# A change to a kernel

A Trainium2 kernel in raw Bass for eight cores. Each change is traced through the code before it is run; then its result is given, and at the end why.

## The inputs

From the reference program:

~~~python
D_MODEL = 1024
BATCH = 1
SEQ = 16384
DEPTH = 1
DEC_BATCH = 2
DEC_SEQ = 8192
PAST_LEN = 128
N_GROUPS = 3
WINDOWS = (128, 512, 2048)
DILATIONS = (1, 4, 16)
HEADS_PER_GROUP = 8
HEAD_DIM = 64
ATTN_WIDTH = HEADS_PER_GROUP * HEAD_DIM
QKV_WIDTH = N_GROUPS * ATTN_WIDTH
CONV_WIDTH = 512
CONV_K = 3
N_BRANCH = 2
IN_WIDTH = 3 * QKV_WIDTH + ATTN_WIDTH + 4 * CONV_WIDTH + N_BRANCH * D_MODEL
RMS_EPS = 1e-6
NEG_BIG = -1e30
kernel_name = "hybrid_dilated_attn_shortconv_encoder"
def setup_inputs(seed: int = 0) -> dict:
    key = jax.random.key(seed)
    ks = jax.random.split(key, 10)
    f32 = jnp.float32
    x_prompt = jax.random.normal(ks[0], (BATCH, SEQ, D_MODEL), f32)
    x_sample = jax.random.normal(ks[1], (DEC_BATCH, DEC_SEQ, D_MODEL), f32)
    norm_g = 1.0 + 0.02 * jax.random.normal(ks[2], (DEPTH, D_MODEL), f32)
    w_in = jax.random.normal(ks[3], (DEPTH, D_MODEL, IN_WIDTH), f32) * D_MODEL ** -0.5
    b_gate = 0.01 * jax.random.normal(ks[4], (DEPTH, N_BRANCH * D_MODEL), f32)
    conv_w = jax.random.normal(ks[5], (DEPTH, CONV_K, CONV_WIDTH), f32) * CONV_K ** -0.5
    w_attn_out = jax.random.normal(ks[6], (DEPTH, ATTN_WIDTH, D_MODEL), f32) * ATTN_WIDTH ** -0.5
    w_conv_out = jax.random.normal(ks[7], (DEPTH, CONV_WIDTH, D_MODEL), f32) * CONV_WIDTH ** -0.5
    w_o = jax.random.normal(ks[8], (DEPTH, D_MODEL, D_MODEL), f32) * D_MODEL ** -0.5
    final_g = 1.0 + 0.02 * jax.random.normal(ks[9], (D_MODEL,), f32)
    return {"x_prompt": x_prompt, "x_sample": x_sample, "norm_g": norm_g, "w_in": w_in,
            "b_gate": b_gate, "conv_w": conv_w, "w_attn_out": w_attn_out,
            "w_conv_out": w_conv_out, "w_o": w_o, "final_g": final_g}
~~~

## The kernel

This version passes the check below. Parts that the changes do not touch are left out, as marked.

~~~python
import numpy as np
import ml_dtypes
import concourse.bass as bass
import concourse.mybir as mybir
from concourse.bass_utils import run_bass_kernel_spmd
F32 = mybir.dt.float32
BF16 = mybir.dt.bfloat16
AF = mybir.ActivationFunctionType
ALU = mybir.AluOpType
NCORES = 8
D = 1024
INW = 9216
TOK_CORE = 4096
NHALF = 2
NOWN = 2048
XROWS = 6144
OWN0 = 1024
EPS = 1e-6
DIL = (1, 4, 16)
C_Q, C_K, C_V, C_ZA, C_HC, C_GB, C_GC, C_ZB, C_G = 0, 1536, 3072, 4608, 5120, 5632, 6144, 6656, 7168
X_BYTES = 84224
NT = XROWS // 128
NWS = 8
EMBED_WAIT = ("pe", "act", "dve", "pool")
VB_T = 192
def _slopes():
    n = 24
    s = 2.0 ** (-8.0 * np.arange(1, n + 1) / n)
    return s.astype(np.float32).reshape(3, 8)
def _etab():
    sl = _slopes()
    out = np.zeros((24, 128, 256), np.float32)
    off = np.arange(128).astype(np.int64)
    for t, base in enumerate((-64, 64)):
        ad = np.abs((off[:, None] + base) - off[None, :])
        valid = ad <= 64
        for g in range(3):
            for h in range(8):
                e = np.exp((-sl[g, h] * DIL[g]) * ad.astype(np.float32)).astype(np.float32)
                out[g * 8 + h, :, t * 128:(t + 1) * 128] = np.where(valid, e, 0.0)
    return out.astype(ml_dtypes.bfloat16)
def _patterns():
    idx = np.arange(128)
    p = np.zeros((128, 2, 64), np.float32)
    p[:, 0, :] = (idx < 64)[:, None]
    p[:, 1, :] = (idx >= 64)[:, None]
    return p.astype(ml_dtypes.bfloat16).reshape(128, 128)
class Res:
    __slots__ = ("ready", "free", "name")
    def __init__(self, name=""):
        self.ready = {}
        self.free = {}
        self.name = name
def _merge(dst, src):
    for k, v in src.items():
        if dst.get(k, 0) < v:
            dst[k] = v
class Eng:
    def __init__(self, name, semname, is_pe=False):
        self.name = name
        self.semname = semname
        self.count = 0
        self.waited = {}
        self.prog = []
        self.is_pe = is_pe
class View:
    def __init__(self, ap2d):
        self.t = ap2d.tensor
        self.off = ap2d.offset
        self.ps = ap2d.ap[0][0]
        self.w = ap2d.ap[1][1]
        self.base = ap2d
    def ap(self, col, dims, p0=0, npart=128):
        return bass.AP(self.t, self.off + p0 * self.ps + col, [[self.ps, npart]] + [list(d) for d in dims])
    def cols(self, c0, n, p0=0, npart=128):
        return self.ap(c0, [[1, n]], p0, npart)
class Builder:
    def __init__(self):
        self.nc = bass.Bass("TRN2", target_bir_lowering=False)
        self.engs = {
            "pe": Eng("pe", "s_pe", True),
            "act": Eng("act", "s_act"),
            "dve": Eng("dve", "s_dve"),
            "pool": Eng("pool", "s_pool"),
            "sp": Eng("sp", "s_sp"),
        }
        self.dma_counts = {}
        self.epoch = {}
        self.semnames = ["s_pe", "s_act", "s_dve", "s_pool"]
# ... lines 90 to 104 left out
    def op(self, eng, fn, reads=(), writes=(), signal=True, noepoch=False):
        E = self.engs[eng]
        wl = self._waits(E, reads, writes, noepoch)
        tok = None
        if signal:
            E.count += 1
            tok = (E.semname, E.count)
        E.prog.append((wl, fn, tok, 1))
        if tok:
            for r in reads:
                if r.free.get(tok[0], 0) < tok[1]:
                    r.free[tok[0]] = tok[1]
            for w in writes:
                if w.ready.get(tok[0], 0) < tok[1]:
                    w.ready[tok[0]] = tok[1]
        return tok
    def pe_group(self, fns, reads=(), writes=()):
        E = self.engs["pe"]
        wl = self._waits(E, reads, writes, False)
        E.count += 1
        tok = (E.semname, E.count)
        n = len(fns)
        for i, fn in enumerate(fns):
            E.prog.append((wl if i == 0 else [], fn, tok if i == n - 1 else None, 1))
        for r in reads:
            if r.free.get(tok[0], 0) < tok[1]:
                r.free[tok[0]] = tok[1]
        for w in writes:
            if w.ready.get(tok[0], 0) < tok[1]:
                w.ready[tok[0]] = tok[1]
        return tok
    def dma(self, queue, semname, out, in_, reads=(), writes=(), noepoch=False):
        E = self.engs[queue]
        wl = self._waits(E, reads, writes, noepoch)
        if semname not in self.dma_counts:
            self.dma_counts[semname] = 0
            self.semnames.append(semname)
        self.dma_counts[semname] += 16
        tok = (semname, self.dma_counts[semname])
        E.prog.append((wl, lambda e: e.dma_start(out=out, in_=in_), tok, 16))
        for r in reads:
            if r.free.get(tok[0], 0) < tok[1]:
                r.free[tok[0]] = tok[1]
        for w in writes:
            if w.ready.get(tok[0], 0) < tok[1]:
                w.ready[tok[0]] = tok[1]
        return tok
    def barrier(self):
        ep = {}
        for k in ("pe", "act", "dve", "pool"):
            E = self.engs[k]
            if E.count:
                ep[E.semname] = E.count
        for s, v in self.dma_counts.items():
            ep[s] = v
        self.epoch = ep
class Buf:
    def __init__(self, view, res):
        self.v = view
        self.r = res
def build_program():
    B = Builder()
    nc = B.nc
    op, pe_group, dma = B.op, B.pe_group, B.dma
    xw = nc.dram_tensor("xw", [XROWS, D], F32, kind="ExternalInput")
    w_in = nc.dram_tensor("w_in", [INW, D], F32, kind="ExternalInput")
    w_ao = nc.dram_tensor("w_ao", [512, D], F32, kind="ExternalInput")
    w_co = nc.dram_tensor("w_co", [512, D], F32, kind="ExternalInput")
    w_o = nc.dram_tensor("w_o", [D, D], F32, kind="ExternalInput")
    gvec = nc.dram_tensor("gvec", [128, D], F32, kind="ExternalInput")
    fgvec = nc.dram_tensor("fgvec", [128, D], F32, kind="ExternalInput")
    cfp_d = nc.dram_tensor("cfp", [128, 32], F32, kind="ExternalInput")
    cbf_d = nc.dram_tensor("cbf", [128, 256], BF16, kind="ExternalInput")
    et_d = nc.dram_tensor("etab", [24 * 128, 256], BF16, kind="ExternalInput")
    y_d = nc.dram_tensor("y", [TOK_CORE, D], F32, kind="ExternalOutput")
    ga_d = nc.dram_tensor("ga_s", [4 * 128, TOK_CORE], BF16)
    gc_d = nc.dram_tensor("gc_s", [4 * 128, TOK_CORE], BF16)
    KOV = (1, 4, 16)
    GORD = (1, 2, 0)
    k_d = [nc.dram_tensor("k_s%d" % g, [128, KOV[g] * 128], BF16) for g in range(3)]
    v2_d = nc.dram_tensor("v2_s", [128, 32 * VB_T], BF16)
    v_d = [nc.dram_tensor("v_s%d" % g, [128, KOV[g] * VB_T], BF16) for g in range(3)]
    import contextlib
    es = contextlib.ExitStack()
    with es:
        def sb(name, shape, dt):
            return es.enter_context(nc.sbuf_tensor(name, shape, dt))
        WT = XROWS
        hnT_t = sb("hnT", [128, 8 * WT], BF16)
        wbf_t = sb("wbf", [128, NWS * 1024], BF16)
        et_t = sb("et", [128, 2 * 1536], BF16)
        X_t = sb("X", [128, X_BYTES // 2], BF16)
        cf_t = sb("cf", [128, 64], F32)
        stat_t = sb("stat", [128, 32], F32)
        cbf_t = sb("cbfs", [128, 256], BF16)
        patt_t = sb("patt", [128, 128], BF16)
        ps_t = es.enter_context(nc.psum_tensor("ps", [128, 4096], F32))
        sem = {}
        dma_sem_names = (["d_w%d" % i for i in range(NWS)] + ["d_cw%d" % i for i in range(8)]
                         + ["d_e0", "d_e1", "d_c", "d_c2", "d_gb", "d_fg", "d_wao", "d_wco", "d_g31", "d_vs20", "d_vs21"]
                         + ["d_xa%d" % i for i in range(6)] + ["d_x3%d" % i for i in range(6)] + ["d_y%d" % i for i in range(6)]
                         + ["d_ks%d" % i for i in range(3)] + ["d_vs%d" % i for i in range(3)]
                         + ["d_kl%d" % i for i in range(2)] + ["d_vl%d" % i for i in range(2)]
                         + ["d_ga%d" % i for i in range(2)] + ["d_gc%d" % i for i in range(2)]
                         + ["d_la%d" % i for i in range(2)] + ["d_lc%d" % i for i in range(2)]
                         + ["d_wo%d" % i for i in range(8)])
        for sname in ["s_pe", "s_act", "s_dve", "s_pool"] + dma_sem_names:
            sem[sname] = es.enter_context(nc.semaphore(sname))
        hnT = View(hnT_t[:])
        wbf = View(wbf_t[:])
        etv = View(et_t[:])
        cf = View(cf_t[:])
        stat = View(stat_t[:])
        patc = View(cbf_t[:, 0:128])
        patt = View(patt_t[:])
        ident = View(cbf_t[:, 128:256])
        XG = [Res("x%d" % i) for i in range((X_BYTES + 127) // 128)]
        def xg(boff, nbytes):
            return XG[boff // 128:(boff + nbytes + 127) // 128]
        def xr(boff, nbytes, dt):
            a = X_t[:, boff // 2:(boff + nbytes) // 2]
            if dt == F32:
                a = a.bitcast(F32)
            return View(a)
        def xb(boff, nbytes, dt):
            return Buf(xr(boff, nbytes, dt), xg(boff, nbytes))
        def bank(b, nb=1):
            return View(ps_t[:, 512 * b:512 * (b + nb)])
        def bank_bf(b):
            return View(ps_t[:, 512 * b:512 * (b + 1)].bitcast(BF16))
        R_bank = [Res("bank%d" % i) for i in range(8)]
        R_h = [Res("h%d" % i) for i in range(NT)]
        R_wbf = [Res() for _ in range(NWS)]
        R_et = [Res(), Res()]
        R_const = Res("const")
        R_cbf = Res()
        R_mh = Res()
        R_stat = [Res() for _ in range(8)]
        R_patt = Res()
        R_gad = [[Res() for _ in range(8)] for _ in range(4)]
        R_gcd = [Res() for _ in range(8)]
        R_kd = [Res() for _ in range(3)]
        R_vd = [Res() for _ in range(3)]
        def hres(a, b):
            return R_h[a // 128:(b - 1) // 128 + 1]
        xa = [xb(4096 * i, 4096, F32) for i in range(6)]
        CWX = 24576
        U_ = [xb(40960 + 2176 * i, 2064, F32) for i in range(4)]
        GZ_ = [xb(49664 + 2176 * i, 2056, F32) for i in range(4)]
        hcs_ = [xb(58368 + 2048 * i, 2048, F32) for i in range(2)]
        sz_ = [xb(62464 + 2048 * i, 2048, F32) for i in range(2)]
        ca_ = xb(66560, 2064, F32)
        gcs_ = [xb(68736 + 1152 * i, 1040, BF16) for i in range(2)]
        gb_ = xb(71040, 4096, F32)
        xn_ = [xb(75136 + 2048 * i, 2048, BF16) for i in range(4)] + [Buf(View(et_t[:, 1536:2560]), [R_et[1]])]
        QT0, KT0, VB0 = 0, 4096, 12288
        qt_ = [xb(24576 * i + QT0, 4096, BF16) for i in range(2)]
        kt_ = [xb(24576 * i + KT0, 8192, BF16) for i in range(2)]
        vb_ = [xb(24576 * i + VB0, 12288, BF16) for i in range(2)]
        vb32_ = [xr(24576 * i + VB0, 12288, F32) for i in range(2)]
        ACC0 = 49152
        acc_ = xb(ACC0, 16384, F32)
        pr_ = [xb(65536 + 2048 * i, 2048, BF16) for i in range(3)]
        rsc_ = [xb(71680 + 2048 * i, 2048, F32) for i in range(2)]
        th_ = [xb(75776 + 2048 * i, 2048, F32) for i in range(2)]
        gst_ = [xb(79872 + 1024 * i, 1024, BF16) for i in range(2)]
        wao_ = xb(0, 8192, BF16)
        wco_ = xb(8192, 8192, BF16)
        GA_ = [xb(16384, 4096, BF16), xb(24576, 4096, BF16)]
        GC_ = [xb(20480, 4096, BF16), xb(28672, 4096, BF16)]
        gx_ = [xb(o_, 2048, BF16) for o_ in (45056, 47104, 34816, 32768, 36864, 38912, 40960, 43008)]
        g31_ = xb(81920, 2048, BF16)
        vst_ = [xb(81920 + 768 * i, 768, BF16) for i in range(2)]
        vst32 = [xr(81920 + 768 * i, 768, F32) for i in range(2)]
        R_v2 = Res()
        vsc = {"i": 0, "pat": None}
        R_jk = Res()
        junk_ = Buf(View(et_t[:, 2048:3072]), [R_jk])
        wo_ = [xb(49152 + 2048 * i, 2048, BF16) for i in range(8)]
        x3_ = [xb(65536 + 4096 * i, 4096, F32) for i in range(4)]
        def hf32(kt):
            a = hnT_t[:, kt * WT + 5120:kt * WT + 6144]
            return View(a.bitcast(F32))
        tga_ = [Buf(hf32(i), [Res()]) for i in range(4)]
        tgc_ = [Buf(hf32(4 + i), [Res()]) for i in range(4)]
        fgV = View(et_t[:, 0:2048].bitcast(F32))
        R_mrg = [[Res() for _ in range(8)] for _ in range(2)]
        def mrg(m, dt_):
            return hnT.cols(dt_ * WT + m * 512, 512)
        CF_HB, CF_CW, CF_FL, CF_BG, CF_MH = 0, 16, 28, 32, 48
        def load_consts():
            op("dve", lambda e: e.memset(cf.cols(CF_MH, 1), -0.5), writes=[R_mh])
            dma("sp", "d_c", View(cbf_t[:]).base, cbf_d.ap(), writes=[R_cbf])
            first[1][LS]()
            dma("sp", "d_gb", gb_.v.base, bass.AP(gvec, 0, [[D, 128], [1, D]]), writes=R_gb)
            dma("sp", "d_c2", cf.cols(CF_CW, 32), cfp_d.ap(), writes=[R_const])
            op("dve", lambda e: e.tensor_scalar(out=cf.cols(CF_HB, 16), in0=cf.cols(CF_BG, 16), scalar1=0.5,
                                                scalar2=None, op0=ALU.mult), reads=[R_const], writes=[R_const])
            for k in range(2):
                op("dve", lambda e, k=k: e.tensor_scalar(out=patt.cols(64 * k, 64), in0=patc.cols(64 * k, 64),
                                                         scalar1=cf.cols(CF_FL + 3 * k, 1), scalar2=1.0,
                                                         op0=ALU.mult, op1=ALU.add), reads=[R_const, R_cbf], writes=[R_patt])
        def wload(sname, dst, col, res, after=()):
            dma("pool", sname, dst, bass.AP(w_in, col * D, [[D, 128], [1, D]]), reads=after, writes=res)
        def unit_blocks(hp, h, g):
            o = g * 512 + hp * 128
            if g < 2 or h:
                return [C_Q + o, C_K + o, C_V + o]
            if hp % 2:
                return [C_Q + o, C_K + o]
            return [C_Q + o, C_K + o, C_V + o, C_V + o + 128]
        wblocks = []
        for hp in range(4):
            for h in range(NHALF):
                for g in GORD:
                    wblocks += unit_blocks(hp, h, g)
                wblocks.append(C_ZA + hp * 128)
        for dt_ in range(4):
            wblocks.append(C_G + dt_ * 128)
            if dt_ < 3:
                wblocks.append(C_G + 1024 + dt_ * 128)
        wst = {"issued": 0, "i": 0}
        def wnext(expect_col):
            i = wst["i"]
            assert wblocks[i] == expect_col, (i, wblocks[i], expect_col)
            assert i < wst["issued"] <= i + NWS
            wst["i"] += 1
            return i % NWS
        def wahead(n):
            upto = min(wst["i"] + n, len(wblocks))
            while wst["issued"] < upto:
                i = wst["issued"]
                s = i % NWS
                wload("d_w%d" % s, wbf.cols(s * 1024, 1024), wblocks[i], [R_wbf[s]])
                wst["issued"] += 1
        def w_slot(s):
            return (lambda kt: wbf.cols(s * 1024 + kt * 128, 128)), [R_wbf[s]]
        def w_buf(b):
            return (lambda kt: b.v.cols(kt * 128, 128)), b.r
        def act_copy(out, in_, reads, writes):
            return op("act", lambda e: e.activation(out=out, in_=in_, func=AF.Copy), reads=reads, writes=writes)
        def dve_copy(out, in_, reads, writes):
            return op("dve", lambda e: e.tensor_copy(out=out, in_=in_), reads=reads, writes=writes)
        def proj_fm(bk, w, t0, n, c0=0):
            wf, wr = w
            bv = bank(bk)
            fns = []
            for kt in range(8):
                fns.append(lambda e, kt=kt: e.matmul(bv.cols(c0, n), lhsT=wf(kt), rhs=hnT.cols(kt * WT + t0, n),
                                                     start=(kt == 0), stop=(kt == 7)))
            return pe_group(fns, reads=wr + hres(t0, t0 + n), writes=[R_bank[bk]])
        stat_ctr = {"i": 0}
        def rms_stat(src, src_res, junk=junk_, eng="pool"):
            k = stat_ctr["i"] % 8
            stat_ctr["i"] += 1
            r = R_stat[k]
            c0 = 3 * k
            op("act", lambda e: e.activation(out=junk.v.base, in_=src, func=AF.Square,
                                             accum_out=stat.cols(c0, 1)),
               reads=src_res, writes=junk.r + [r])
            op(eng, lambda e: e.tensor_scalar(out=stat.cols(c0 + 1, 1), in0=stat.cols(c0, 1), scalar1=1.0 / D,
# ... lines 366 to 370 left out
        def p1_stages(i, ti):
# ... lines 372 to 375 left out
            def L():
                dma("sp", xsem, xt.v.base, bass.AP(xw, ti * 128 * D, [[D, 128], [1, D]]),
                    writes=xt.r)
            def S():
                st["rstd"], st["rs"] = rms_stat(xt.v.base, xt.r, xn)
            def N():
                rstd, rs = st["rstd"], st["rs"]
                op("dve", lambda e: e.scalar_tensor_tensor(out=xn.v.base, in0=xt.v.base, scalar=rstd,
                                                           in1=gb_.v.base, op0=ALU.mult, op1=ALU.mult),
                   reads=xt.r + [rs] + R_gb, writes=xn.r)
            def T():
                pb = bank_bf(bk)
                fns = []
                for kt in range(8):
                    fns.append(lambda e, kt=kt: e.transpose(out=pb.cols(kt * 128, 128),
                                                            in_=xn.v.cols(kt * 128, 128), identity=ident.base))
                pe_group(fns, reads=xn.r + [R_cbf], writes=[R_bank[bk]])
            def E():
                cp = dve_copy if i in (1, 3, 7) else act_copy
                cp(hnT.ap(ti * 128, [[WT, 8], [1, 128]]), bank_bf(bk).ap(0, [[128, 8], [1, 128]]),
                   [R_bank[bk]], [R_h[ti]])
# ... lines 397 to 407 left out
        p1ev.sort(key=lambda x: x[:3])
        p1pos = {"i": 0}
        def p1_until(t):
            while p1pos["i"] < len(p1ev) and p1ev[p1pos["i"]][0] <= t:
                p1ev[p1pos["i"]][3]()
                p1pos["i"] += 1
        cwb = []
        for i in range(16):
            if i < 8:
                cwb.append(("d_w%d" % i, Buf(View(wbf_t[:, i * 1024:(i + 1) * 1024]), [R_wbf[i]])))
            else:
                cwb.append(("d_cw%d" % (i - 8), xb(CWX + 2048 * (i - 8), 2048, BF16)))
        def conv_wload(ct, after=(), js=(0, 1, 2, 3)):
            for j in js:
                c = (C_HC, C_GC, C_ZB, C_GB)[j]
                sname, b = cwb[4 * ct + j]
                wload(sname, b.v.base, c + ct * 128, b.r, after)
        aring = {"i": 0}
        def abank():
            aring["i"] += 1
            return aring["i"] % 6
        cstep = {"i": 0}
        stores = []
        def conv_step(ct, c, mid0=None, mid=None, mid2=None):
            k = cstep["i"] % 2
            cstep["i"] += 1
            w_hc, w_gc, w_zb, w_gb = (w_buf(cwb[4 * ct + j][1]) for j in range(4))
            U, GZ, hcs, sz, ca, gcs = U_[ct], GZ_[ct], hcs_[k], sz_[k], ca_, gcs_[k]
            s = OWN0 + 512 * c
            def edge(tok, ucol):
                be = abank()
                proj_fm(be, w_hc, tok, 1, 0)
                proj_fm(be, w_gc, tok, 1, 1)
                act_copy(hcs.v.cols(0, 1), bank(be).cols(0, 1), [R_bank[be]], hcs.r)
                op("dve", lambda e: e.tensor_tensor(out=U.v.cols(ucol, 1), in0=bank(be).cols(1, 1),
                                                    in1=hcs.v.cols(0, 1), op=ALU.mult),
                   reads=[R_bank[be]] + hcs.r, writes=U.r)
            b_hc, b_gc, b_zb, b_gb = abank(), abank(), abank(), abank()
            proj_fm(b_hc, w_hc, s, 512)
            act_copy(hcs.v.base, bank(b_hc).cols(0, 512), [R_bank[b_hc]], hcs.r)
            proj_fm(b_gc, w_gc, s, 512)
            op("dve", lambda e: e.tensor_tensor(out=U.v.cols(2, 512), in0=bank(b_gc).cols(0, 512), in1=hcs.v.base,
                                                op=ALU.mult), reads=[R_bank[b_gc]] + hcs.r, writes=U.r)
            if mid0 is not None:
                mid0()
            proj_fm(b_zb, w_zb, s, 512)
            op("act", lambda e: e.activation(out=sz.v.base, in_=bank(b_zb).cols(0, 512), func=AF.Silu),
               reads=[R_bank[b_zb]], writes=sz.r)
            if mid is not None:
                mid()
            proj_fm(b_gb, w_gb, s, 512)
            op("dve", lambda e: e.tensor_tensor(out=GZ.v.cols(1, 512), in0=bank(b_gb).cols(0, 512), in1=sz.v.base,
                                                op=ALU.mult), reads=[R_bank[b_gb]] + sz.r, writes=GZ.r)
            if mid2 is not None:
                mid2()
            if c == 0:
                edge(OWN0 - 1, 1)
            if c == 7:
                edge(OWN0 + TOK_CORE, 514)
            a0 = 1 if c == 0 else 0
            n = 513 - a0 if c == 7 else 512 - a0
            cw0, cw1, cw2 = (cf.cols(CF_CW + ct * 3 + k_, 1) for k_ in range(3))
            cav = ca.v.cols(0, n)
            op("dve", lambda e: e.tensor_scalar(out=cav, in0=U.v.cols(a0 + 1, n), scalar1=cw1, scalar2=None, op0=ALU.mult),
               reads=U.r + [R_const], writes=ca.r)
            op("dve", lambda e: e.scalar_tensor_tensor(out=cav, in0=U.v.cols(a0, n), scalar=cw0, in1=cav,
                                                       op0=ALU.mult, op1=ALU.add), reads=U.r + ca.r, writes=ca.r)
            op("dve", lambda e: e.scalar_tensor_tensor(out=cav, in0=U.v.cols(a0 + 2, n), scalar=cw2, in1=cav,
                                                       op0=ALU.mult, op1=ALU.add), reads=U.r + ca.r, writes=ca.r)
            op("dve", lambda e: e.tensor_tensor(out=gcs.v.cols(0, n), in0=cav, in1=GZ.v.cols(a0, n), op=ALU.mult),
               reads=ca.r + GZ.r, writes=gcs.r)
            if c < 7:
                dve_copy(U.v.cols(0, 2), U.v.cols(512, 2), U.r, U.r)
                dve_copy(GZ.v.cols(0, 1), GZ.v.cols(512, 1), GZ.r, GZ.r)
            o0 = 512 * c - 1 + a0
            stores.append(lambda: dma("sp", "d_gc%d" % k, bass.AP(gc_d, ct * 128 * TOK_CORE + o0, [[TOK_CORE, 128], [1, n]]),
                                      gcs.v.cols(0, n), reads=gcs.r, writes=R_gcd[max(c - 1, 0):c + 1]))
        LS, SS, NS, TS, ES = range(5)
        def pipe(events):
            for (st_, i) in events:
                first[i][st_]()
        pipe([(LS, 0)])
        conv_wload(0, (), (0,))
        load_consts()
        pipe([(LS, i) for i in range(2, 6)])
        pipe([(SS, 0), (SS, 1), (NS, 0), (TS, 0)])
        conv_wload(0, (), (1,))
        pipe([(SS, 2), (NS, 1), (TS, 1), (ES, 0)])
        conv_wload(0, (), (2,))
        pipe([(SS, 3), (NS, 2), (TS, 2), (ES, 1)])
        conv_wload(0, (), (3,))
        pipe([(SS, 4), (NS, 3), (TS, 3), (ES, 2), (NS, 4), (ES, 3)])
        pipe([(LS, i) for i in range(6, 9)])
        for i in range(5, 9):
            pipe([(SS, i), (NS, i)])
            if i > 6:
                conv_wload(1, (), ((0, 1), (2, 3))[i - 7])
        conv_wload(2)
        conv_wload(3)
        stepi = 0
        for sc in range(4):
            for ct in range(4):
                for c in (2 * sc, 2 * sc + 1):
                    if stepi == 0:
                        conv_step(ct, c, lambda: pipe([(TS, 4), (TS, 5), (ES, 4), (ES, 5)]),
                                  lambda: pipe([(TS, 6), (TS, 7), (ES, 6), (ES, 7)]),
                                  lambda: pipe([(TS, 8), (ES, 8)]))
                        stepi += 1
                        continue
                    conv_step(ct, c)
                    stepi += 1
                    p1_until(21.5 + (stepi - 8) * 1.3)
                    stores.pop(0)()
                if sc == 3 and ct == 0:
                    wahead(3)
                if sc == 3 and ct == 1:
                    wahead(4)
        stores.pop(0)()
        p1_until(1e9)
        KTN = (17, 20, 32)
        pbank = {"i": 0}
        pb_ring = {"r": (0, 1, 7)}
        def next_pbank():
            pbank["i"] += 1
            r = pb_ring["r"]
            return r[pbank["i"] % len(r)]
        units = [(hp, h, g) for hp in range(4) for h in range(NHALF) for g in GORD]
        def k_start(g, h):
            return OWN0 + NOWN * h - 64 * DIL[g]
        def proj_pieces(u, sq, sk, sv=None, sv2=None):
            hp, h, g = units[u]
            par = u % 2
            d = DIL[g]
            qt, kt, vb = qt_[par], kt_[par], vb_[par]
            nt, nov = KTN[g], KOV[g]
            nload = nov if h else 0
            pieces = []
            def vsub(t0, n):
                return xg(24576 * par + VB0 + t0 * 2 * VB_T, n * 2 * VB_T)
            def ksub(t0, n):
                return xg(24576 * par + KT0 + t0 * 256, n * 256)
            def start_piece():
                if nload:
                    dma("sp", "d_kl%d" % par, kt.v.cols(0, nload * 128), k_d[g].ap(), reads=[R_kd[g]], writes=ksub(0, nload))
                    if g == 2 and hp % 2:
                        dma("sp", "d_vl%d" % par, vb.v.cols(0, nload * VB_T),
                            bass.AP(v2_d, (32 - nload) * VB_T, [[32 * VB_T, 128], [1, nload * VB_T]]),
                            reads=[R_v2], writes=vsub(0, nload))
                    else:
                        dma("sp", "d_vl%d" % par, vb.v.cols(0, nload * VB_T), v_d[g].ap(), reads=[R_vd[g]], writes=vsub(0, nload))
                if sv is None:
                    dma("sp", "d_vl%d" % par, vb.v.cols(0, nt * VB_T),
                        bass.AP(v2_d, 0, [[32 * VB_T, 128], [1, nt * VB_T]]), reads=[R_v2], writes=vsub(0, nt))
                    return
                op("dve", lambda e: e.memset(vb32_[par].ap(32 + nload * VB_T // 2, [[VB_T // 2, nt - nload], [1, 32]]),
                                             1.0019378662109375), writes=vsub(nload, nt - nload))
                e0 = nt - nov if h else 0
                op("dve", lambda e: e.tensor_copy(out=vb.v.ap(64 + VB_T * e0, [[VB_T, nov], [1, 64]]),
                                                  in_=patt.ap(64 * h, [[0, nov], [1, 64]])),
                   reads=[R_patt], writes=vsub(e0, nov))
            def permuted(dst, c, per):
                if g == 0:
                    return dst.v.ap(512 * c, [[1, 512]]), [[1, 512]]
                if g == 1:
                    return (dst.v.ap(128 * c, [[512, 4], [1, 128]]) if per else dst.v.ap(512 * c, [[128, 4], [1, 128]]),
                            [[1, 4], [4, 128]])
                return dst.v.ap(2048 * (c // 4) + 32 * (c % 4), [[128, 16], [1, 32]]), [[1, 16], [16, 32]]
            for c in range(4):
                def qpiece(c=c):
                    bk = next_pbank()
                    proj_fm(bk, w_slot(sq), OWN0 + NOWN * h + 512 * c, 512)
                    o, idims = permuted(qt, c, True)
                    act_copy(o, bank(bk).ap(0, idims), [R_bank[bk]], qt.r)
                pieces.append((512, qpiece))
            pieces.append((0, start_piece))
            ks = k_start(g, h)
            def kpiece(c, n=512):
                def run():
                    bk = next_pbank()
                    off = c if g == 0 else 512 * c
                    proj_fm(bk, w_slot(sk), ks + off, n)
                    if g == 0:
                        o, idims = kt.v.ap(off, [[1, n]]), [[1, n]]
                    else:
                        o, idims = permuted(kt, c, False)
                    act_copy(o, bank(bk).ap(0, idims), [R_bank[bk]], kt.r)
                return run
            def vpiece(t0, n):
                def run():
                    bk = next_pbank()
                    bv = bank(bk)
                    fns = []
                    lo, hi = 10 ** 9, 0
                    wf, wr = w_slot(sv)
                    for tt in range(n):
                        t = t0 + tt
                        if g == 0:
                            p0 = ks + 128 * t
                        elif g == 1:
                            p0 = ks + 512 * (t // 4) + t % 4
                        else:
                            p0 = ks + 2048 * (t // 16) + t % 16
                        lo, hi = min(lo, p0), max(hi, p0 + 127 * d + 1)
                        for kk in range(8):
                            fns.append(lambda e, tt=tt, kk=kk, p0=p0: e.matmul(
                                bv.cols(tt * 128, 128), lhsT=hnT.ap(kk * WT + p0, [[d, 128]]),
                                rhs=wf(kk), start=(kk == 0), stop=(kk == 7)))
                    pe_group(fns, reads=wr + hres(lo, hi), writes=[R_bank[bk]])
                    dve_copy(vb.v.ap(t0 * VB_T, [[VB_T, n], [128, 2], [1, 64]]),
                             bv.ap(0, [[128, n], [64, 2], [1, 64]]), [R_bank[bk]], vsub(t0, n))
                return run
            def vpair(t0):
                def run():
                    bk = next_pbank()
                    bv = bank(bk)
                    fns = []
                    lo, hi = 10 ** 9, 0
                    s0, s1 = min(sv, sv2), max(sv, sv2)
                    oa, ob_ = (0, 128) if sv < sv2 else (128, 0)
                    for tt in range(2):
                        t = t0 + tt
                        p0 = ks + 2048 * (t // 16) + t % 16
                        lo, hi = min(lo, p0), max(hi, p0 + 127 * d + 1)
                        for kk in range(8):
                            fns.append(lambda e, tt=tt, kk=kk, p0=p0: e.matmul(
                                bv.cols(tt * 256, 256), lhsT=hnT.ap(kk * WT + p0, [[d, 128]]),
                                rhs=wbf.ap(s0 * 1024 + kk * 128, [[(s1 - s0) * 1024, 2], [1, 128]]),
                                start=(kk == 0), stop=(kk == 7)))
                    pe_group(fns, reads=[R_wbf[sv], R_wbf[sv2]] + hres(lo, hi), writes=[R_bank[bk]])
                    dve_copy(vb.v.ap(t0 * VB_T, [[VB_T, 2], [128, 2], [1, 64]]),
                             bv.ap(oa, [[256, 2], [64, 2], [1, 64]]), [R_bank[bk]], vsub(t0, 2))
                    k = vsc["i"] % 2
                    vsc["i"] += 1
                    vst = vst_[k]
                    pat = 0 if t0 < 16 else 2
                    if vsc["pat"] != (hp, pat):
                        vsc["pat"] = (hp, pat)
                        vsc["left"] = 2
                    if vsc["left"]:
                        vsc["left"] -= 1
                        if pat == 2:
                            op("dve", lambda e: e.memset(vst32[k].ap(32, [[VB_T // 2, 2], [1, 32]]), 1.0019378662109375), writes=vst.r)
                        else:
                            op("dve", lambda e: e.tensor_copy(out=vst.v.ap(64, [[VB_T, 2], [1, 64]]),
                                                              in_=patt.ap(64 * pat, [[0, 2], [1, 64]])), reads=[R_patt], writes=vst.r)
                    dve_copy(vst.v.ap(0, [[VB_T, 2], [128, 2], [1, 64]]), bv.ap(ob_, [[256, 2], [64, 2], [1, 64]]),
                             [R_bank[bk]], vst.r)
                    dma("sp", "d_vs2%d" % k, bass.AP(v2_d, t0 * VB_T, [[32 * VB_T, 128], [1, 2 * VB_T]]),
                        vst.v.cols(0, 2 * VB_T), reads=vst.r, writes=[R_v2])
                return run
            if g == 0:
                if h:
                    kl = [(512, kpiece(128 + 512 * c)) for c in range(4)]
                else:
                    kl = [(512, kpiece(512 * c)) for c in range(4)] + [(128, kpiece(2048, 128))]
            else:
                kl = [(512, kpiece(c)) for c in range(nload // 4, nt // 4)]
            vl = [(128 * min(4, nt - t0), vpiece(t0, min(4, nt - t0))) for t0 in range(nload, nt, 4)]
            if sv is None:
                vl = []
            elif sv2 is not None:
                vl = [(512, vpair(t0)) for t0 in range(0, nt, 2)]
            pieces += kl + vl
            def save_piece():
                t0 = nt - nov
                dma("sp", "d_ks%d" % g, k_d[g].ap(), kt.v.cols(t0 * 128, nov * 128), reads=ksub(t0, nov), writes=[R_kd[g]])
                if sv is not None:
                    dma("sp", "d_vs%d" % g, v_d[g].ap(), vb.v.cols(t0 * VB_T, nov * VB_T), reads=vsub(t0, nov), writes=[R_vd[g]])
            if h == 0:
                pieces.append((0, save_piece))
            return pieces
        prc = {"i": 0}
        def acc_res(quad):
            return xg(ACC0 + 2048 * quad, 2048) + xg(ACC0 + 8192 + 2048 * quad, 2048)
        def att_stages(u):
            hp, h, g = units[u]
            par, es_ = u % 2, hp % 2
            qt, kt, vb = qt_[par], kt_[par], vb_[par]
            items = []
            def tiles(quad, bi):
                if g == 0:
                    return 4 * quad + bi, 4 * quad + bi + 1
                if g == 1:
                    return 4 * bi + quad, 4 * (bi + 1) + quad
                return 4 * quad + bi, 16 + 4 * quad + bi
            qj = [(q_, j_) for j_ in range(2) for q_ in range(4)] if g == 1 else [(q_, j_) for q_ in range(4) for j_ in range(2)]
            for quad, j in qj:
                if True:
                    st = {}
                    sb_ = 2 + 2 * (len(items) % 2)
                    def stage_a(quad=quad, j=j, st=st, sb_=sb_):
                        pslot = prc["i"] % 3
                        prc["i"] += 1
                        st["pslot"] = pslot
                        fns = []
                        ta, tb = tiles(quad, 2 * j), tiles(quad, 2 * j + 1)
                        q0 = (quad * 4 + 2 * j) * 128
                        if g == 2:
                            mms = [(ta[0], 0, 0, 128), (ta[1], 128, 0, 128), (tb[0], 256, 128, 128), (tb[1], 384, 128, 128)]
                        else:
                            assert ta[1] == tb[0]
                            mms = [(ta[0], 0, 0, 128), (ta[1], 128, 0, 256), (tb[1], 384, 128, 128)]
                        for (tk, o, qo, n) in mms:
                            for hh in range(2):
                                bv = bank(sb_ + hh)
                                fns.append(lambda e, tk=tk, o=o, qo=qo, n=n, bv=bv, hh=hh: e.matmul(
                                    bv.cols(o, n), lhsT=kt.v.cols(tk * 128, 128, 64 * hh, 64),
                                    rhs=qt.v.cols(q0 + qo, n, 64 * hh, 64), start=True, stop=True))
                        kres = []
                        for tk in (ta[0], ta[1], tb[0], tb[1]):
                            kres += xg(24576 * par + KT0 + tk * 256, 256)
                        pe_group(fns, reads=kres + qt.r, writes=[R_bank[sb_], R_bank[sb_ + 1]])
                    def stage_e(st=st, sb_=sb_):
                        pslot = st["pslot"]
                        prv = pr_[pslot].v
                        for hh in range(2):
                            op("act", lambda e, bv=bank(sb_ + hh), hh=hh: e.activation(
                                out=prv.cols(hh * 512, 512), in_=bv.cols(0, 512), func=AF.Exp, scale=0.125),
                               reads=[R_bank[sb_ + hh]], writes=xg(65536 + 2048 * pslot + 1024 * hh, 1024))
                    def stage_m(st=st):
                        pslot = st["pslot"]
                        prv = pr_[pslot].v
                        for hh in range(2):
                            pres = xg(65536 + 2048 * pslot + 1024 * hh, 1024)
                            eoff = es_ * 1536 + (g * 2 + hh) * 256
                            op("dve", lambda e, hh=hh, eoff=eoff: e.tensor_tensor(
                                out=prv.ap(hh * 512, [[256, 2], [1, 256]]),
                                in0=prv.ap(hh * 512, [[256, 2], [1, 256]]),
                                in1=etv.ap(eoff, [[0, 2], [1, 256]]), op=ALU.mult),
                               reads=pres + [R_et[es_]], writes=pres)
                    def stage_b(quad=quad, j=j, st=st):
                        pslot = st["pslot"]
                        prv = pr_[pslot].v
                        ob = 6
                        bv = bank(ob)
                        fns = []
                        vres = []
                        for b2 in range(2):
                            for tk in tiles(quad, 2 * j + b2):
                                vres += xg(24576 * par + VB0 + tk * 2 * VB_T, 2 * VB_T)
                        ta, tb = tiles(quad, 2 * j), tiles(quad, 2 * j + 1)
                        if g == 2:
# ... lines 750 to 754 left out
                        for hh in range(2):
                            for (tk, po, oo, n, st_, sp_) in mms:
                                fns.append(lambda e, tk=tk, po=po, oo=oo, n=n, st_=st_, sp_=sp_, hh=hh: e.matmul(
                                    bv.cols(hh * 256 + oo, n), lhsT=vb.v.cols(tk * VB_T + 64 * hh, 128),
                                    rhs=prv.cols(hh * 512 + po, n), start=st_, stop=sp_))
                        pe_group(fns, reads=pr_[pslot].r + vres, writes=[R_bank[ob]])
                        av_ = acc_.v
                        if g == 1:
                            act_copy(av_.ap(quad + 1024 * j, [[NOWN, 2], [4, 256]]), bv.ap(0, [[256, 2], [1, 256]]),
                                     [R_bank[ob]], acc_res(2 * j) + acc_res(2 * j + 1))
                            return
# ... lines 766 to 776 left out
        def finalize_parts(hp, h, sza, cc):
# ... lines 778 to 785 left out
            def gate_in(bk):
                proj_fm(bk, w_slot(sza), OWN0 + NOWN * h + 512 * cc, 512)
                op("act", lambda e: e.activation(out=th.v.base, in_=bank(bk).cols(0, 512), func=AF.Tanh, scale=0.5),
                   reads=[R_bank[bk]], writes=th.r)
            def gate_out(bk):
                op("dve", lambda e: e.scalar_tensor_tensor(out=th.v.base, in0=th.v.base, scalar=1.0,
                                                           in1=bank(bk).cols(0, 512), op0=ALU.add, op1=ALU.mult),
                   reads=[R_bank[bk]] + th.r, writes=th.r)
            def part0():
                if late:
                    gate_in(6 + cc % 2)
                act_copy(rsc.v.cols(0, 512, 0, 64), accV.cols(ca, 512, 64, 64), ares, rsc.r)
                act_copy(rsc.v.cols(0, 512, 64, 64), accV.cols(cb, 512, 0, 64), ares, rsc.r)
            def recip(q):
                op("dve", lambda e: e.reciprocal(out=rsc.v.cols(256 * q, 256), in_=rsc.v.cols(256 * q, 256)),
                   reads=rsc.r, writes=rsc.r)
            def part1():
                if late:
                    gate_out(6 + cc % 2)
                    recip(0)
                    return
                recip(0)
                bk = next_pbank()
                gate_in(bk)
                gate_out(bk)
            def part2():
                recip(1)
# ... lines 813 to 826 left out
        def load_etab(hp):
            es_ = hp % 2
            for g in range(3):
                src = bass.AP(et_d, (g * 8 + 2 * hp) * 128 * 256, [[256, 128], [128 * 256, 2], [1, 256]])
                dma("sp", "d_e%d" % es_, etv.ap(es_ * 1536 + g * 512, [[256, 2], [1, 256]]), src, writes=[R_et[es_]])
        slots = {}
        def take_slots(u):
            hp, h, g = units[u]
            slots[u] = tuple(wnext(col) for col in unit_blocks(hp, h, g))
            if g == 0:
                slots[("za", hp, h)] = wnext(C_ZA + hp * 128)
        def c_weights_1():
            dma("pool", "d_wao", wao_.v.ap(0, [[D, 4], [1, D]]), bass.AP(w_ao, 0, [[D, 128], [128 * D, 4], [1, D]]),
                writes=wao_.r)
            dma("pool", "d_wco", wco_.v.ap(0, [[D, 4], [1, D]]), bass.AP(w_co, 0, [[D, 128], [128 * D, 4], [1, D]]),
                writes=wco_.r)
        def c_weights_2(which):
            for i in which:
                dt_, j = 4 + i // 2, i % 2
                wload("d_cw%d" % i, gx_[i].v.base, C_G + 1024 * j + dt_ * 128, gx_[i].r)
        def c_weights_3(which):
            for dt_ in which:
                dma("pool", "d_wo%d" % dt_, wo_[dt_].v.base, bass.AP(w_o, dt_ * 128 * D, [[D, 128], [1, D]]), writes=wo_[dt_].r)
        def load_chunk(c):
            m = c % 2
            dma("sp", "d_la%d" % m, GA_[m].v.ap(0, [[512, 4], [1, 512]]),
                bass.AP(ga_d, 512 * c, [[TOK_CORE, 128], [128 * TOK_CORE, 4], [1, 512]]),
                reads=[R_gad[hp][c] for hp in range(4)], writes=GA_[m].r)
            dma("sp", "d_lc%d" % m, GC_[m].v.ap(0, [[512, 4], [1, 512]]),
                bass.AP(gc_d, 512 * c, [[TOK_CORE, 128], [128 * TOK_CORE, 4], [1, 512]]),
                reads=[R_gcd[c]], writes=GC_[m].r)
        gw0 = {}
        def gate_w(dt_, j):
            if (dt_, j) == (3, 1):
                return w_buf(g31_)
            if dt_ < 4:
                return w_slot((gw0["i"] + 2 * dt_ + j) % NWS)
            return w_buf(gx_[2 * (dt_ - 4) + j])
        def gate_mm(c, dt_, j, bk):
            k = dt_ % 4
            proj_fm(bk, gate_w(dt_, j), OWN0 + 512 * c, 512)
            t = (tga_, tgc_)[j][k]
            op("act", lambda e: e.activation(
                out=t.v.base, in_=bank(bk).cols(0, 512), func=AF.Tanh,
                bias=cf.cols(CF_HB + 8 * j + dt_, 1), scale=0.5),
               reads=[R_bank[bk], R_const], writes=t.r + R_h[40:48])
# ... lines 873 to 880 left out
        def fin_add(hp, h, cc):
            for part_, (lag, fn) in enumerate(finalize_parts(hp, h, slots[("za", hp, h)], cc)):
                at = gi[0] + lag
                if hp == 3 and h == 1:
                    at = glast[0] + 3 * (cc + 1) + part_
                fin.append((at, part_, fn))
            fin.sort(key=lambda x: x[0])
            fin_run()
        def fin_run():
            while fin and fin[0][0] <= gi[0]:
                fin.pop(0)[2]()
        pend = []
        nu = len(units)
        for u, (hp, h, g) in enumerate(units):
# ... lines 895 to 902 left out
            else:
                gw0["i"] = wst["i"]
                wahead(7)
                wload("d_g31", g31_.v.base, C_G + 1024 + 3 * 128, g31_.r)
                for dt_ in range(4):
                    for j in range(2):
                        def gpiece(dt_=dt_, j=j):
                            gate_mm(0, dt_, j, next_pbank())
# ... lines 911 to 916 left out
            def do_b(ib, items=items, g=g, hp=hp, h=h):
                items[ib][3]()
                if g == 0 and ib % 2 == 1:
                    fin_add(hp, h, ib // 2)
# ... lines 921 to 947 left out
        c_weights_2(range(3, 8))
        dma("sp", "d_fg", fgV.base, bass.AP(fgvec, 0, [[D, 128], [1, D]]), writes=R_et + [R_jk])
        def merge_step(c, dt_):
            m = c % 2
# ... lines 952 to 971 left out
            op("dve", lambda e: e.tensor_tensor(out=mrg(m, dt_), in0=tga.v.base, in1=tgc.v.base, op=ALU.add),
               reads=tga.r + tgc.r, writes=[R_mrg[m][dt_]] + hal_m)
        x3t_ = [xb(16384, 4096, F32), xb(20480, 4096, F32)]
        def x3_slot(i):
            return (4 + i - 30, x3t_[i - 30]) if i >= 30 else (i % 4, x3_[i % 4])
        def x3_load(i):
            s, x3b = x3_slot(i)
            dma("sp", "d_x3%d" % s, x3b.v.base, bass.AP(xw, (OWN0 + 128 * i) * D, [[D, 128], [1, D]]), writes=x3b.r)
# ... lines 980 to 1031 left out
        def out_fin(i):
            rstd, rs = out_st[i]
            s, x3 = x3_slot(i)
            op("dve", lambda e: e.scalar_tensor_tensor(out=x3.v.base, in0=x3.v.base, scalar=rstd,
                                                       in1=fgV.base, op0=ALU.mult, op1=ALU.mult),
               reads=x3.r + [rs] + R_et, writes=x3.r)
            dma("sp", "d_y%d" % s, bass.AP(y_d, 128 * i * D, [[D, 128], [1, D]]), x3.v.base, reads=x3.r)
        done = {"mm": 0, "fin": 0}
        def out_tick(b0):
            i = done["mm"]
            out_mm(i, b0)
            done["mm"] += 1
            if done["fin"] < i:
                out_fin(done["fin"])
                done["fin"] += 1
            if i + 2 < 30:
                x3_load(i + 2)
# ... lines 1049 to 1090 left out
        def covering(sname, c):
            return c
        engmap = {"pe": "tensor", "act": "scalar", "dve": "vector", "pool": "gpsimd", "sp": "sync"}
        with nc.Block() as block:
            def make(kind):
                E = B.engs[kind]
# ... lines 1097 to 1126 left out
_CACHE = {}
def _core_layout():
    lay = []
    for c in range(4):
        lay.append((0, 4096 * c, 16384))
    for b in range(2):
        for c in range(2):
            lay.append((1 + b, 4096 * c, 8192))
    return lay
def kernel(x_prompt, x_sample, norm_g, w_in, b_gate, conv_w, w_attn_out, w_conv_out, w_o, final_g):
# ... lines 1137 to 1156 left out
    in_maps = []
    for (sid, t0, S) in lay:
        xs = seqs[sid]
        xwin = np.zeros((XROWS, D), np.float32)
        lo, hi = t0 - 1024, t0 + 5120
        a, b = max(lo, 0), min(hi, S)
        xwin[a - lo:b - lo] = xs[a:b]
        flags = np.zeros((128, 4), np.float32)
        if t0 == 0:
            flags[:, 0] = -1.0
        if t0 + 4096 == S:
            flags[:, 3] = -1.0
        cfp = np.ascontiguousarray(np.concatenate([cw, flags, bg], axis=1).astype(np.float32))
# ... lines 1170 to 1177 left out
~~~

## The check

Each version is built for the chip and then run in the instruction-level simulator with its race detector on. The run must end, and the outputs must be finite and agree with the reference within bounds. A version can fail by a data race, a semaphore race, a deadlock, NaN or inf, wrong values, a read of memory that it has not written, or a refusal by the build. The simulator fills memory that was never written with NaN and refuses most reads of bytes that still belong to an earlier tile.

## Change 1, to the kernel above

~~~diff
--- before.py
+++ after.py
@@ -492,11 +492,11 @@
         pipe([(LS, i) for i in range(2, 6)])
         pipe([(SS, 0), (SS, 1), (NS, 0), (TS, 0)])
         conv_wload(0, (), (1,))
-        pipe([(SS, 2), (NS, 1), (TS, 1), (ES, 0)])
+        pipe([(SS, 2), (NS, 1), (TS, 1), (SS, 3), (ES, 0)])
         conv_wload(0, (), (2,))
-        pipe([(SS, 3), (NS, 2), (TS, 2), (ES, 1)])
+        pipe([(NS, 2), (TS, 2), (ES, 1)])
         conv_wload(0, (), (3,))
-        pipe([(SS, 4), (NS, 3), (TS, 3), (ES, 2), (NS, 4), (ES, 3)])
+        pipe([(NS, 3), (ES, 2), (TS, 3), (ES, 3), (SS, 4), (NS, 4)])
         pipe([(LS, i) for i in range(6, 9)])
         for i in range(5, 9):
             pipe([(SS, i), (NS, i)])
@@ -634,8 +634,6 @@
                                 rhs=wbf.ap(s0 * 1024 + kk * 128, [[(s1 - s0) * 1024, 2], [1, 128]]),
                                 start=(kk == 0), stop=(kk == 7)))
                     pe_group(fns, reads=[R_wbf[sv], R_wbf[sv2]] + hres(lo, hi), writes=[R_bank[bk]])
-                    dve_copy(vb.v.ap(t0 * VB_T, [[VB_T, 2], [128, 2], [1, 64]]),
-                             bv.ap(oa, [[256, 2], [64, 2], [1, 64]]), [R_bank[bk]], vsub(t0, 2))
                     k = vsc["i"] % 2
                     vsc["i"] += 1
                     vst = vst_[k]
@@ -650,8 +648,10 @@
                         else:
                             op("dve", lambda e: e.tensor_copy(out=vst.v.ap(64, [[VB_T, 2], [1, 64]]),
                                                               in_=patt.ap(64 * pat, [[0, 2], [1, 64]])), reads=[R_patt], writes=vst.r)
-                    dve_copy(vst.v.ap(0, [[VB_T, 2], [128, 2], [1, 64]]), bv.ap(ob_, [[256, 2], [64, 2], [1, 64]]),
+                    act_copy(vst.v.ap(0, [[VB_T, 2], [128, 2], [1, 64]]), bv.ap(ob_, [[256, 2], [64, 2], [1, 64]]),
                              [R_bank[bk]], vst.r)
+                    dve_copy(vb.v.ap(t0 * VB_T, [[VB_T, 2], [128, 2], [1, 64]]),
+                             bv.ap(oa, [[256, 2], [64, 2], [1, 64]]), [R_bank[bk]], vsub(t0, 2))
                     dma("sp", "d_vs2%d" % k, bass.AP(v2_d, t0 * VB_T, [[32 * VB_T, 128], [1, 2 * VB_T]]),
                         vst.v.cols(0, 2 * VB_T), reads=vst.r, writes=[R_v2])
                 return run
~~~

### Trace

1. The hunks in order.
- Hunk 1 reorders the prologue. `(SS, 3)` moves ahead of `(ES, 0)`, `(ES, 2)` ahead of `(TS, 3)`, and `(SS, 4), (NS, 4)` behind `(ES, 3)`. It touches `xa`, `xn_`, `stat` slots, the transpose banks, `R_h`, `s_act`, `s_dve`, `s_pe` and `s_pool`.
- Hunk 2 removes the `dve_copy` from `bv` at `oa` into `vb` directly after the `pe_group` of `vpair`.
- Hunk 3 turns the copy from `bv` at `ob_` into `vst` from `dve_copy` into `act_copy`, and puts the removed `dve_copy` after it. It touches `R_bank[bk]`, `vst.r`, `vsub(t0, 2)` and `d_vs20`/`d_vs21`.

2. Hunk 1, order per tile. Does a stage now precede its producer? Tile 3 runs S, N, T, E as `(SS,3)`, `(NS,3)`, `(TS,3)`, `(ES,3)`, and its load comes earlier in `range(2, 6)`. Tile 2 keeps `(TS,2)` before `(ES,2)`. Tile 4 has `(SS,4)` then `(NS,4)`, so `st["rstd"]` is set before `N` reads it. The S calls still come in the order 0 to 4, so the `stat` slots are k = 0 to 4 at columns 0, 3, 6, 9, 12.

3. Hunk 1, buffer reuse. `S` writes its junk into `xn`. There are five `xn_` buffers; the choice of `xn`, `xt` and `bk` is in left-out lines of `p1_stages`. `(SS,3)` already preceded `(TS,2)`, and `(SS,2)` already preceded `(TS,1)`. Each access declares its resources (`writes=junk.r + [r]`, `reads=xn.r + [R_cbf]`). For banks, `(ES,2)` before `(TS,3)` and `(ES,3)` earlier only shorten the time a bank is held. Every token waited on comes from an instruction issued earlier in program order, so no wait cycle forms. The printed lines show no fault here.

4. Where `vpair` runs. It needs `sv2`, which `unit_blocks` gives for g = 2, h = 0 and even hp. That is unit u = 1 (hp 0) and u = 13 (hp 2). With `nt = 32`, t0 runs 0, 2, …, 30, which is 16 trips, and `bk` cycles through the printed ring `(0, 1, 7)`.

5. Operands of the new `act_copy`. The input is fp32 PSUM, `[[256,2],[64,2],[1,64]]`. The highest column is 128 + 256 + 64 + 63 = 511, inside the bank. The output is bf16 SBUF with columns 0–63, 128–191, 192–255 and 320–383 of the 384 in `vst`. ScalarE may read PSUM and write SBUF, and `qpiece` uses the same helper. The `pe_group` writes both 256-column halves before either read, through `writes=[R_bank[bk]]`.

6. Ordering on `vst`. Trip t0 = 0 has k = 0, pat = 0 and left = 2, so VectorE copies `patt` into columns 64–127 and 256–319. Trip t0 = 2 does the same for k = 1; t0 = 16 and 18 run the memset. `vst.r` then holds an `s_dve` token in `ready`, and the ScalarE write adds an `s_act` token. The DMA has `reads=vst.r`, so it sees both. The next write to that slot declares `writes=vst.r` and finds the `d_vs2k` token in `free`. The body of `_waits` is left out; the tokens it needs are all recorded.

7. Do the two readers of bank `bk` have an order? The `act_copy` declares reads `[R_bank[bk]]` and writes `vst.r`. The `dve_copy` declares reads `[R_bank[bk]]` and writes `vsub(t0, 2)`. In `op`, a read records only `r.free[tok[0]] = tok[1]`; `ready` of the bank holds the PE token. The written granules are disjoint: `vst` lies at bytes 81920–83455, while `vsub` for par = 1 starts at 24576 + 12288 = 36864 and ends at 49152. No declared write of the ScalarE copy is read or written by the VectorE copy.

8. Trips by hand. At t0 = 0 the ScalarE copy can wait for the PE token and the `patt` copy; the VectorE copy follows the `patt` copy on its own queue and needs the same PE token. Both are released together. At t0 = 4 (left = 0) and at t0 = 30 no VectorE instruction is added, and both copies hang on the PE token, with ScalarE also on the earlier store of `vst`. Nothing makes VectorE wait for this `s_act` count.

9. Do disjoint columns help? The copies read columns at `oa` and `ob_`, 0 and 128 apart, on all 128 partitions. The Trainium skill, "PSUM — Partial Sum Buffer", states that a ScalarE read and a VectorE read on one bank and quadrant collide, even on disjoint columns, raising an error and returning wrong data. Before the change both copies sat on VectorE's queue; now two engines share the bank unordered.

10. Weighing. Hunk 1 shows no fault, and the operands and `vst` are covered. The read against read on `R_bank[bk]` is missing an order on every trip of `vpair`, first at u = 1, t0 = 0. The uncertainty is the unprinted `_waits` and whether the detector flags two reads. The forecast is a PSUM bank conflict, reported as a data race.

Verdict before the run: it fails with a data race (chance of passing: 30 in 100).

### Result

The version failed with a data race.

~~~text
PsumBankConflict: PSUM bank conflict (core 0): DVE READ(ps) and the earlier Activation READ(ps) both use PSUM bank 0, partitions 0-31, and nothing orders them: the earlier instruction is Activation instruction #197 and engine DVE is only synchronized with Activation instructions through #193.
Prior Instruction I-1346 : ACT Activation wait:S[s_dve]>=285 out=[dt.bfloat16@X_set+40960:[[42112, 128], [192, 2], [128, 2], [1, 64]]] in=[dt.float32@ps_set+128:[[4096, 128], [256, 2], [1, 128]], 0, 1, 0] func=ActivationFunctionType.Copy  update:S[s_act]++1
Current Instruction I-3448 : DVE TensorCopy wait:S[s_dve]>=282 out=[dt.bfloat16@X_set+18432:[[42112, 128], [192, 2], [128, 2], [1, 64]]] in=[dt.float32@ps_set:[[4096, 128], [256, 2], [1, 128]]]  update:S[s_dve]++1
~~~

## Trying a fix

Steps 7 to 10 found this. Activation #197 (I-1346, input `ps_set+128`, output element 40960, byte 81920) and DVE I-3448 (output element 18432, byte 36864) are the t0 = 0 copies of u = 1 on bank 0. VectorE needs a wait for that `s_act` count.

~~~diff
--- before.py
+++ after.py
@@ -652,5 +652,5 @@
                              [R_bank[bk]], vst.r)
                     dve_copy(vb.v.ap(t0 * VB_T, [[VB_T, 2], [128, 2], [1, 64]]),
-                             bv.ap(oa, [[256, 2], [64, 2], [1, 64]]), [R_bank[bk]], vsub(t0, 2))
+                             bv.ap(oa, [[256, 2], [64, 2], [1, 64]]), [R_bank[bk]] + vst.r, vsub(t0, 2))
                     dma("sp", "d_vs2%d" % k, bass.AP(v2_d, t0 * VB_T, [[32 * VB_T, 128], [1, 2 * VB_T]]),
                         vst.v.cols(0, 2 * VB_T), reads=vst.r, writes=[R_v2])
~~~

Reading `vst.r` gives the VectorE copy the `s_act` token on every trip, as `hcs.r` does in `edge`. The ScalarE copy waits only for work issued earlier, so no wait cycle forms. The copy also leaves an `s_dve` token in `free`, which the next write of that slot waits for. The matmul group reusing the bank still finds both readers' tokens. The remaining risk is the left-out `_waits` and a later fault the first one hid. Chance of passing: 93 in 100.

The patched version passed the check.

The run confirms that the `s_act` wait through `vst.r` orders the two reads of the bank, and that no later fault hid behind the first; the patched version was not run on a chip. The patch cures the fault and keeps the ScalarE copy and the new prologue. It gives up any overlap of the two copies. Listing `R_bank[bk]` among the writes of the `act_copy` is another place to mend, not run. The try said that it rested on the left-out `_waits`.

## Why change 1 failed

The rule comes from the Trainium skill, "PSUM — Partial Sum Buffer": two engines must not access one bank and quadrant at once, reads and disjoint columns included. Before the change both copies were `dve_copy`, so one engine alone read the bank after the `pe_group`. A chip could be harmed: by that page an overlap raises `PSUM_COLLISION`, and readers mostly get wrong data.

The trace in hindsight. Step 7 decided it, and step 9 supplied the rule. Step 8 is right that the VectorE copy follows the `patt` copy on its own queue and needs the PE token. Only "Both are released together" is not borne out: the printed waits are `s_dve` 282 for the VectorE copy and 285 for the ScalarE copy, and the message counts the ScalarE copy as the earlier one. The missing order stands. The results settle both doubts of step 10: no wait linked the two reads, and the detector flags them. Steps 3, 4 and 6 rested on left-out lines. The patched version keeps the reordered prologue and passed, which clears that hunk for the simulator.

To carry over. When one of two copies out of the same PSUM bank and quadrant moves to another engine, check that a wait, direct or through other instructions, orders the two readers. A tracker that records reads only as `free` tokens adds no wait between two reads, and disjoint columns in the same bank and quadrant do not protect.
